# A change to a kernel

A Trainium2 kernel in raw Bass. Each change is traced through the code before it is run; then its result is given, and at the end why.

## The inputs

From the reference program:

~~~python
D_MODEL = 1024
BATCH = 1
SEQ = 128
DEPTH = 2
DEC_BATCH = 1
DEC_SEQ = 512
PAST_LEN = 256
GRID_W = 64
HEAD_DIM = 64
MIX_WIDTH = D_MODEL
GROUP_WIDTH = MIX_WIDTH // 4
GROUP_HEADS = GROUP_WIDTH // HEAD_DIM
GLA_HEADS = GROUP_HEADS
GLA_LOWRANK = 16
GLA_TAU = 16.0
GLA_CHUNK = 64
SWA_HEADS = GROUP_HEADS
SWA_KV_HEADS = 2
SWA_WINDOW = 128
SWA_BLOCK = 128
NA_HEADS = GROUP_HEADS
NA_KH = 8
NA_KW = 16
GDN_HEADS = GROUP_HEADS
GDN_CONV = 3
GDN_CHUNK = 64
D_FF = 2816
N_EXPERTS = 8
TOP_K = 2
D_FF_EXPERT = 1024
N_DENSE = (DEPTH + 1) // 2
N_MOE = DEPTH // 2
ROPE_BASE = 10000.0
CTX_BLOCK = 128
EPS = 1e-6
NEG_INF = -1e30
SWA_KV_WIDTH = SWA_KV_HEADS * HEAD_DIM
IN_SPLITS = [GROUP_WIDTH] * 4 + [GLA_LOWRANK] * 2 + [GROUP_WIDTH, SWA_KV_WIDTH, SWA_KV_WIDTH] + [GROUP_WIDTH] * 3 + [GROUP_WIDTH] * 4 + [GDN_HEADS] * 4
IN_COLS = sum(IN_SPLITS)
kernel_name = 'hybrid_parallel_heads_diffusion_step'
~~~

The reference program's inputs, by name, type and shape:

~~~text
x_prompt: float32 [1, 128, 1024]
x_sample: float32 [1, 512, 1024]
cache_swa_k: float32 [1, 2, 2, 256, 64]
cache_swa_v: float32 [1, 2, 2, 256, 64]
cache_na_k: float32 [1, 2, 4, 256, 64]
cache_na_v: float32 [1, 2, 4, 256, 64]
state_gla: float32 [1, 2, 2, 4, 64, 64]
state_gdn: float32 [1, 2, 2, 4, 64, 64]
c: float32 [1, 1024]
c_ctx: float32 [1024]
w_mod: float32 [2, 1024, 6144]
b_mod: float32 [2, 6144]
norm1_g: float32 [2, 1024]
norm2_g: float32 [2, 1024]
w_in: float32 [2, 1024, 3376]
w_out: float32 [2, 1024, 1024]
gla_wup: float32 [2, 2, 16, 256]
gla_bup: float32 [2, 2, 256]
gla_onorm: float32 [2, 64]
swa_qnorm: float32 [2, 64]
swa_knorm: float32 [2, 64]
swa_sink: float32 [2, 4]
na_qnorm: float32 [2, 64]
na_knorm: float32 [2, 64]
na_rpb: float32 [2, 4, 15, 31]
gdn_conv: float32 [2, 3, 768]
gdn_alog: float32 [2, 2, 4]
gdn_dtbias: float32 [2, 2, 4]
gdn_onorm: float32 [2, 64]
ffn_w1: float32 [1, 1024, 2816]
ffn_w3: float32 [1, 1024, 2816]
ffn_w2: float32 [1, 2816, 1024]
moe_router: float32 [1, 1024, 8]
moe_w1: float32 [1, 8, 1024, 1024]
moe_w3: float32 [1, 8, 1024, 1024]
moe_w2: float32 [1, 8, 1024, 1024]
~~~

## The kernel

This version passes the check below. Parts that the changes do not touch are left out, as marked.

~~~python
from contextlib import ExitStack
import numpy as np
import concourse.bass as bass
from concourse import mybir
F32 = mybir.dt.float32
BF16 = mybir.dt.bfloat16
F16 = mybir.dt.float16
ALU = mybir.AluOpType
ACT = mybir.ActivationFunctionType
AX = mybir.AxisListType
P = 128
D = 1024
KT = D // P
NP_TOK, NS_TOK = 128, 512
T = NP_TOK + NS_TOK
STREAMS = ((0, NP_TOK), (NP_TOK, T))
PIECES = ((0, 512), (512, T))
DEPTH = 2
L = 64
# ... lines 20 to 22 left out
FF = 2816
NE = 8
WCOL = 256
SLOT = KT * WCOL
NSLOT = 4
W_SCALE = 512.0
N_MOD, N_IN, N_OUT = 6 * D // WCOL, 12, D // WCOL
DENSE_ITEMS = FF // WCOL
EXPERT_ITEMS = 4
CAP = 128
# ... lines 33 to 37 left out
AQ, AK, AV, SMALL, AR, SQ, SK, NQ, NK, DQ, DK, DV, DR = 0, 2, 4, 6, 7, 9, 11, 12, 14, 16, 18, 20, 22
NBLK = 24
R_BETA, R_DEC = 32, (64, 96)
C_N1, C_N2, C_BMOD, C_BUP, C_AON, C_SQN, C_SKN, C_SINK, C_NQN, C_NKN, C_CONV, C_ALOG, C_DTB, C_DON, C_EPS, C_ONE, \
    C_ZERO = 0, 8, 16, 64, 68, 69, 70, 71, 75, 76, 77, 95, 96, 97, 98, 99, 100
NPAR = 101
OA, OB, OC, OD = 0, 2, 4, 6
def build(nc, A):
    with ExitStack() as ctx:
        def sb(name, shape, dt=F32):
            return ctx.enter_context(nc.sbuf_tensor(name, shape, dt))
        def sem(name):
            return ctx.enter_context(nc.semaphore(name))
        xT = sb("xT", [P, KT, T])
        hT = sb("hT", [P, KT, T])
        pj = sb("pj", [P, NBLK, T])
        vtok = sb("vtok", [P, 5, V_COLS])
        scan = sb("scan", [P, 8, T])
        ring = sb("ring", [P, NSLOT, SLOT])
        work = sb("work", [P, 20, 256])
        ident = sb("ident", [P, P])
        ones = sb("ones", [P, P])
        blk = sb("blk", [P, P])
        sel = sb("sel", [P, 4, P])
# ... lines 62 to 68 stand in the diff
        cv = sb("cv", [P, 2, V_COLS])
        st_a = [sb(f"st_a{s}", [P, 2, 2, L]) for s in range(2)]
        st_d = [sb(f"st_d{s}", [P, 2, 2, L]) for s in range(2)]
        par = sb("par", [P, DEPTH, NPAR])
        wup = sb("wup", [32, DEPTH, 4, P])
        cT = sb("cT", [P, KT, 2])
        mod = sb("mod", [P, 48, 2])
        s1 = sb("s1", [P, 2, KT, 2])
# ... lines 77 to 80 left out
        before = sb("before", [P, P], BF16)
        tokid = sb("tokid", [P, 5], F16)
        block_expert = sb("block_expert", [P, BLOCKS], mybir.dt.int32)
        ps = ctx.enter_context(nc.psum_tensor("ps", [P, 8 * 512], F32))
# ... lines 85 to 92 left out
        def pair(n):
            return ps[:, (n % 4) * 1024:(n % 4) * 1024 + T]
        def bank(n, w=512):
            return ps[:, n * 512:n * 512 + w]
# ... lines 97 to 101 left out
        def split_h(phase):
            region = pj[:, 16:24, :].rearrange("p a b -> p (a b)") if phase == "ffn" else scr
            return [x.rearrange("p (k t) -> p k t", k=KT) for x in halves(region, KT * T)]
# ... lines 105 to 117 left out
        w_used = sem("w_used")
        w_loaded += [sem(f"w_loaded{i}") for i in range(NSLOT, NRING)]
        x_loaded = [sem(f"x_loaded{i}") for i in range(2)]
# ... lines 121 to 131 stand in the diff
            gla_masked gla_copied gla_pm gla_state""".split()
        S = {n: sem(n) for n in names}
        block = ctx.enter_context(nc.Block())
        met = {"pe": 0, "dve": 0, "act": 0}
        def meet(who, eng):
            met[who] += 1
            eng.drain().then_inc(meeting, 1)
            eng.wait_ge(meeting, 3 * met[who])
        base_mod = [0, 0]
        base_in, base_out, base_ffn = [0, 0], [0, 0], [0, 0]
# ... lines 142 to 188 left out
        def split_hi(act, phase, n, shift=0, hshift=0):
            act.wait_ge(w_loaded[n % NSLOT], shift * 16 + 16 * uses(n))
            nc.scalar.mul(split_slot(phase, n)[0], ring[:, n % NSLOT, :], W_SCALE).then_inc(S["w_high"], 1)
            n_hi["act"] += 1
        def split_lo(dve, phase, n, shift=0, hshift=0):
            n_hi["dve"] += 1
            dve.wait_ge(S["w_high"], hshift + n_hi["dve"])
            nc.vector.scalar_tensor_tensor(split_slot(phase, n)[1], ring[:, n % NSLOT, :], W_SCALE,
                                           split_slot(phase, n)[0], ALU.mult, ALU.subtract).then_inc(w_used, 1)
        def split_act(act, phase):
            hi, lo = split_h(phase)
            for a in range(0, KT, 4):
                nc.scalar.copy(hi[:, a:a + 4, :], hT[:, a:a + 4, :]).then_inc(S["h_high"], 1)
        def split_dve(dve, phase):
            hi, lo = split_h(phase)
            for a in range(0, KT, 4):
                n_h["dve"] += 1
                dve.wait_ge(S["h_high"], n_h["dve"])
                nc.vector.tensor_tensor(lo[:, a:a + 4, :], hT[:, a:a + 4, :], hi[:, a:a + 4, :], ALU.subtract)
            dve.drain().then_inc(S["h_low"], 1)
        def split_pe(pe):
            n_h["pe"] += 1
            pe.wait_ge(S["h_low"], n_h["pe"])
        n_h = {"dve": 0, "pe": 0}
        def sigmoid(act, l, out, x, scale=1.0):
# ... lines 214 to 241 left out
        def mod_dve(dve, l):
# ... lines 243 to 258 left out
            for w, c in ((0, C_N1), (1, C_N2)):
                nc.vector.scalar_tensor_tensor(s1[:, w], mod[:, 24 * w + 8:24 * w + 16, :], 1.0,
                                               par[:, l, c:c + 8].unsqueeze(2).to_broadcast([P, 8, 2]),
                                               ALU.add, ALU.mult)
            meet("dve", dve)
        def mod_act(act, l):
# ... lines 265 to 312 stand in the diff
        HALF = N_PROD // 2
        vt = vtok[:, :, :].rearrange("p a b -> p (a b)")
        tail = wk[:, 2 * SLOT:2 * SLOT + T]
        gla_dl = wk[:, 2 * SLOT + T:2 * SLOT + T + 40].rearrange("p (e a) -> p e a", e=4)
# ... lines 317 to 327 left out
        def product_pe(pe, l, j):
            hp = split_h("mix")
            if j >= 2:
                pe.wait_ge(S["prod_free_a" if j % 2 else "prod_free_v"], l * HALF + j // 2)
            if j < NBLK:
                n, m = base_in[l] + j // 2, slice(j % 2 * P, j % 2 * P + P)
                pe.wait_ge(w_used, n + 1)
# ... lines 335 to 340 stand in the diff
                h, t = divmod(j - NBLK, 5)
                n, at, c1 = base_in[l] + N_IN + h, slice(t * P, t * P + P), (WCOL, V_COLS - WCOL)[h]
                pe.wait_ge(w_used, n + 1)
                w = w3k(split_slot("mix", n))
# ... lines 345 to 347 left out
            mm.then_inc(S["prod_ready"], 1)
# ... lines 349 to 353 left out
        def decay_pe(pe, l, d):
            if d == 0:
                pe.wait_ge(S["prod_free_v"], l * HALF + 1)
            else:
                pe.wait_ge(S["decay_read"], 2 * l + 1)
# ... lines 359 to 363 left out
        def decay_dve(dve, l, d):
# ... lines 365 to 369 left out
            dve.drain().then_inc(S["decay_read"], 1)
            z = zrows[:, 2 * d:2 * d + 2]
            nc.vector.scalar_tensor_tensor(z, decay[d], 2.0, z, ALU.mult, ALU.subtract).then_inc(S["decay_in"], 1)
        def decay_act(act, l):
# ... lines 374 to 376 left out
            nc.scalar.activation(gla_buf, gla_buf, ACT.Ln, bias=par[:, l, C_ONE:C_ONE + 1],
                                 scale=1.0).then_inc(S["decay_ln"], 1)
# ... lines 379 to 388 left out
        def decay_last_act(act, l):
            act.wait_ge(S["decay_scanned"], l + 1)
            for d in range(2):
                nc.scalar.activation(gla_dl[:, 2 * d:2 * d + 2], decay[d][:, :, (L - 1 if d == 0 else 0)::L], ACT.Exp,
                                     bias=par[:, l, C_ZERO:C_ZERO + 1], scale=1.0 / 16)
        rates = pj[:, SMALL, :]
# ... lines 395 to 576 left out
        def n_ln_act(act, l, i):
            act.wait_ge(S["front_sum"], 6 * l + 5 + i)
            for b in range(2):
                ins = nc.scalar.activation((vrow + [tail])[2 * i + b], pair(2 + b), ACT.Ln, bias=par[:, l, C_EPS:C_EPS + 1],
                                           scale=1.0 / L)
# ... lines 582 to 613 left out
        def conv_exp_act(act, l, q):
            act.wait_ge(S["conv_ready"], 3 * l + q + 1)
            if q == 2:
                act.wait_ge(S["conv_sq"], 2 * l + 1)
            sigmoid(act, l, CONV_E[q], pj[:, 2 * q:2 * q + 2, :]).then_inc(S["conv_exp"], 1)
        def conv_silu_dve(dve, l, q):
# ... lines 620 to 623 left out
            if q < 2:
                nc.vector.tensor_tensor(y, x, x, ALU.mult).then_inc(S["conv_sq"], 1)
        def conv_sum_pe(pe, l, q):
            pe.wait_ge(S["conv_sq"], 2 * l + q + 1)
            if q == 0:
                pe.wait_ge(S["front_ln"], 6 * l + 6)
            else:
                pe.wait_ge(S["conv_r"], 2 * l + 1)
# ... lines 632 to 634 left out
            mm.then_inc(S["conv_sum"], 1)
        def conv_norm_act(act, l, q):
            act.wait_ge(S["conv_sum"], 2 * l + q + 1)
# ... lines 638 to 641 left out
            nc.scalar.activation(r, r, ACT.Exp, bias=par[:, l, C_ZERO:C_ZERO + 1], scale=-0.5).then_inc(S["conv_r"], 1)
        def conv_norm_dve(dve, l, q):
            dve.wait_ge(S["conv_r"], 2 * l + q + 1)
# ... lines 645 to 675 stand in the diff
                if j in (1, 2):
                    decay_pe(pe, l, j - 1)
# ... lines 678 to 684 left out
                    rope_pe(pe, l, j - 16)
                if 19 <= j <= 20:
# ... lines 687 to 694 stand in the diff
                if p % 2 == 0:
                    act.wait_ge(S["prod_ready"], l * N_PROD + p)
                    dst, src = product_out(p - 1)
                    nc.scalar.mul(dst, src, 1.0 / W_SCALE).then_inc(S["prod_free_a"], 1)
# ... lines 699 to 714 left out
                if p in (23, 25):
# ... lines 716 to 724 stand in the diff
            nc.vector.memset(st_d[0][:], 0.0)
            nc.vector.memset(hT[:, OA:OA + 2, :], 0.0)
            for p in range(1, N_PROD + 1):
                if p % 2 == 1:
                    dve.wait_ge(S["prod_ready"], l * N_PROD + p)
                    dst, src = product_out(p - 1)
                    nc.vector.tensor_scalar(dst, src, 1.0 / W_SCALE, None, ALU.mult).then_inc(S["prod_free_v"], 1)
# ... lines 732 to 746 left out
                if p == 4:
# ... lines 748 to 753 stand in the diff
                    s_apply_dve(dve, l)
# ... lines 755 to 764 left out
                if p in (24, 27):
# ... lines 766 to 774 stand in the diff
            for i, ob in enumerate((OA, OD)):
                x = hT[:, ob:ob + 2, :]
                sq = nc.vector.tensor_tensor(wk[:, 2 * i * T:(2 * i + 2) * T].rearrange("p (b t) -> p b t", b=2), x, x, ALU.mult)
            sq.then_inc(S["hn_sq"], 1)
            dve.wait_ge(S["hn_r"], l + 1)
# ... lines 780 to 794 left out
        def scan_out_pe(pe, l):
            meet("pe", pe)
            pe.wait_ge(S["hn_sq"], l + 1)
# ... lines 798 to 800 left out
            mm.then_inc(S["hn_sum"], 1)
            meet("pe", pe)
        def scan_out_act(act, l):
# ... lines 804 to 806 left out
            act.wait_ge(S["hn_sum"], l + 1)
# ... lines 808 to 811 left out
            nc.scalar.activation(r, r, ACT.Exp, bias=par[:, l, C_ZERO:C_ZERO + 1], scale=-0.5).then_inc(S["hn_r"], 1)
# ... lines 813 to 832 left out
        DVE_AT, ACT_AT = interleave(DVE_EARLY, DVE_LATE), interleave(ACT_EARLY, ACT_LATE)
# ... lines 834 to 842 stand in the diff
        def gbuf(w, n, size=512):
# ... lines 844 to 873 left out
            return x.rearrange("p (n two s) -> p n two s", two=2, s=2 ** v)[:, :, which, :]
# ... lines 875 to 880 stand in the diff
                    out = ps[64 * p:64 * p + 64, 7 * 512 + 128 + 8 * a:7 * 512 + 136 + 8 * a]
                    decays = ident[64:P, 64:P].rearrange("p (d x) -> p d x", d=2)[:, :, p:p + 3:2]
                    nc.tensor.matmul(out[:, 0:4].rearrange("p (d g) -> p d g", d=2), rates[64:P, at], decays,
                                     start=True, stop=True)
                    mm = nc.tensor.matmul(out[:, 4:8], rates[:, at], ident[:, R_BETA + p:R_BETA + p + 7:2],
                                          start=True, stop=True)
            mm.then_inc(S["gdn_cols"], 1)
# ... lines 888 to 908 stand in the diff
            nc.vector.tensor_tensor(c_egb, c_egc, c_beta, ALU.mult)
        def gdn_pe(pe, l, w, x):
            K, Q, V = ((lambda h, g, at, r=r: pj[h, r + g, at]) for r in (DK, DQ, DV))
            if x == "P":
                if w >= 2:
                    gdn_wait(pe, "gdn_el", l, w - 2, "s1")
# ... lines 915 to 971 left out
        def gdn_act(act, l, w, i, late):
            zero = par[:, l, C_ZERO:C_ZERO + 1]
            x = (LATE if late else EARLY)[i]
            if x == "P":
# ... lines 976 to 985 left out
                nc.scalar.activation(gbuf(w, G_E), gbuf(w, G_E), ACT.Exp, bias=zero, scale=-1.0).then_inc(S["gdn_cp"], 1)
            elif x[0] == "U" and x != "U0":
                gdn_wait(act, "gdn_mm", l, w, x)
                nc.scalar.copy(gbuf(w, G_US), gbank(w, 0)).then_inc(S["gdn_cp"], 1)
            elif x == "W":
                gdn_wait(act, "gdn_mm", l, w, "W")
                nc.scalar.copy(gbuf(w, G_W, 1024), ps[:, (4 * (w % 2) + 2) * 512:(4 * (w % 2) + 4) * 512]).then_inc(S["gdn_cp"], 1)
            elif x == "NQ":
                gdn_wait(act, "gdn_mm", l, w, "NQ")
                nc.scalar.mul(gbuf(w, G_N), gbank(w, 0), -1.0).then_inc(S["gdn_cp"], 1)
        def level(w, v):
# ... lines 997 to 1003 stand in the diff
            ident8 = eye.unsqueeze(1).to_broadcast([P, 8, L])
            def g8(n):
                return gbuf(w, n).rearrange("p (u c) -> p u c", u=8)
            if x == "P":
# ... lines 1008 to 1017 left out
                tt(g8(G_XT), ident8, g8(G_LV0), ALU.subtract).then_inc(S["gdn_el"], 1)
            elif x == "U0":
                gdn_wait(dve, "gdn_mm", l, w, "U0")
                tt(g8(G_X), ident8, gbank(w, 0).rearrange("p (u c) -> p u c", u=8), ALU.subtract).then_inc(S["gdn_el"], 1)
            elif x[0] == "U":
# ... lines 1023 to 1025 left out
                if v < 5:
                    ins = level(w, v + 1)
                if v == 1:
# ... lines 1029 to 1032 left out
                    tt(gbuf(w, G_QK), gbuf(w, G_QK), gbuf(w, G_E), ALU.mult).then_inc(S["gdn_el"], 1)
                elif v == 2:
                    kb = gbuf(w, G_KB, 1024).rearrange("p (d g n k c) -> p d k g n c", d=2, g=2, n=2, k=2)
                    for d in range(2):
                        tt(kb[:, d, 0], gdir4(gbank(w, 3), d), gcols(c_beta, w, d), ALU.mult)
                        ins = tt(kb[:, d, 1], gdir4(gbank(w, 2), d), gcols(c_egb, w, d), ALU.mult)
                    ins.then_inc(S["gdn_el"], 1)
                elif v == 3:
                    for d in range(2):
                        ins = tt(gdir4(gbuf(w, G_KE), d), gdir4(gbank(w, 2), d), gcols(c_kec, w, d), ALU.mult)
# ... lines 1043 to 1045 left out
                else:
                    for d in range(2):
                        ins = tt(gdir(gbuf(w, G_QD), d), gdir(gbuf(w, G_QD), d), pj[:, DQ:DQ + 2, gtok(w, d)], ALU.mult)
                    ins.then_inc(S["gdn_el"], 1)
            elif x[0] == "X":
                v = int(x[1])
                gdn_wait(dve, "gdn_mm", l, w, x)
                for d in range(2):
# ... lines 1054 to 1058 left out
                    ins = tt(y, y, blocks_of(gbank(w, 1)[:, 256 + 128 * d:384 + 128 * d], v), ALU.subtract)
# ... lines 1060 to 1063 left out
            elif x[0] == "C":
# ... lines 1065 to 1068 left out
                for d in range(2):
# ... lines 1070 to 1075 left out
                    ins = tt(o, o, gbank(w, 3)[:, 2 * L * d:2 * L * d + 2 * L].rearrange("p (g c) -> p g c", g=2), ALU.add)
# ... lines 1077 to 1159 left out
        def attn_dve(dve, l):
# ... lines 1161 to 1167 left out
            def logits(u):
# ... lines 1169 to 1179 left out
                else:
                    t = x["t"] - 1
                    bias = rpb[:, x["h"], 7 - 2 * t:15 - 2 * t, :].rearrange("p m c -> p (m c)")
# ... lines 1183 to 1210 left out
        def attn_act(act, l):
# ... lines 1212 to 1217 left out
            for u in range(NU + 1):
# ... lines 1219 to 1224 left out
                if u > 0:
# ... lines 1226 to 1230 left out
                    nc.scalar.copy(ptbuf(v)[:, 0:n], ps[:, 4 * 512:4 * 512 + n]).then_inc(S["pt_copied"], 1)
# ... lines 1232 to 1235 left out
        def out_pe(pe, l):
            hp = split_h("mix")
            for d in range(KT):
                n = base_out[l] + d // 2
                pe.wait_ge(w_used, n + 1)
                if d >= 4:
                    pe.wait_ge(S["out_free"], l * KT + d - 3)
                w = w3k(split_slot("mix", n))
                m = slice(d % 2 * P, d % 2 * P + P)
                for a, b in PIECES:
                    for k in range(KT):
# ... lines 1247 to 1259 stand in the diff
                                                     xT[:, d, a:b], ALU.mult, ALU.add)
            return ins
        def out_dve(dve, l):
            split_lo(dve, "mix", base_out[l])
            split_lo(dve, "mix", base_out[l] + 1)
            for d in range(KT):
                dve.wait_ge(S["out_ready"], l * KT + d + 1)
# ... lines 1267 to 1273 stand in the diff
        lg3 = wk[:, 0:5 * NE].rearrange("p (t e) -> p t e", t=5)
        ge3 = wk[:, 64:64 + 5 * NE].rearrange("p (t e) -> p t e", t=5)
# ... lines 1276 to 1310 left out
            j = 2 * t + c
            return (ring[:, j // 2, :] if j < 8 else hf[:, 0:SLOT])[:, D * (j % 2):D * (j % 2) + D]
# ... lines 1313 to 1318 stand in the diff
            for g in range(10):
                if g == 7:
# ... lines 1321 to 1333 left out
        def router_act(act):
            def copy(g):
                act.wait_ge(S["ht_ready"], g + 1)
                nc.scalar.copy(htok[:, g // 2, 512 * (g % 2):512 * (g % 2) + 512], bank(1 + g % 7)).then_inc(S["hrow_copied"], 1)
# ... lines 1338 to 1340 left out
            nc.scalar.activation(wk[:, 64:64 + 5 * NE], wk[:, 0:5 * NE], ACT.Exp,
                                 bias=par[:, 1, C_ZERO:C_ZERO + 1]).then_inc(S["rt_exp"], 1)
            for g in range(3, 10):
                copy(g)
        def router_dve(dve):
            tt, ts = nc.vector.tensor_tensor, nc.vector.tensor_scalar
# ... lines 1347 to 1370 left out
            blocks, base, end, t0 = (small[:, 32 + NE * j:40 + NE * j] for j in range(4))
# ... lines 1372 to 1581 left out
        def moe_act(act):
# ... lines 1583 to 1605 left out
            for t in range(5):
                act.wait_ge(y_back[t], 32)
                nc.scalar.activation(ybuf(t, 0), ybuf(t, 0), ACT.Identity, bias=par[:, 1, C_ZERO:C_ZERO + 1],
                                     scale=gates[:, t:t + 1]).then_inc(S["y_scaled"], 1)
# ... lines 1610 to 1613 left out
        def hid_dve(dve, q):
            dve.wait_ge(S["hd_high"], q + 1)
            hi, lo = (x.rearrange("p c s -> p (c s)") for x in hid_buf(q))
            nc.vector.tensor_tensor(lo, bank(6 + q % 2)[:, 0:256], hi, ALU.subtract).then_inc(S["hd_low"], 1)
        def moe_dve(dve):
# ... lines 1619 to 1639 left out
            for t in range(5):
# ... lines 1641 to 1646 left out
                nc.vector.tensor_tensor(y, y, xtok[:, t, :], ALU.add).then_inc(S["y_summed"], 1)
        def act_buf(i):
# ... lines 1649 to 1663 stand in the diff
        def down_pe(pe, n, item, q0):
            pe.wait_ge(w_used, n + 1)
            pe.wait_ge(S["hid_ready"], 2 * item + 2)
            w = w3k(split_slot("ffn", n), 2)
            hid = act_buf(item)
            for d in range(KT):
                q = q0 + d
                pe.wait_ge(S["f_free"], q - 3)
# ... lines 1672 to 1676 left out
        def up_act(act, item, q0):
            for c in range(2):
# ... lines 1679 to 1682 left out
                sigmoid(act, 0, pj[:, 12 + c, :], pair(q), 1.0 / W_SCALE).then_inc(S["f_exp"], 1)
        def up_dve(dve, item, q0):
            hi, lo = act_buf(item)
            for c in range(2):
# ... lines 1687 to 1689 left out
                nc.vector.scalar_tensor_tensor(e, pair(q), 1.0 / W_SCALE, e, ALU.mult,
                                               ALU.mult).then_inc(S["f_free"], 1)
                dve.drain()
                dve.wait_ge(S["f_ready"], q + 2)
                nc.vector.scalar_tensor_tensor(e, pair(q + 1), 1.0 / W_SCALE, e, ALU.mult,
                                               ALU.mult).then_inc(S["f_free"], 1)
                dve.drain()
# ... lines 1697 to 1706 stand in the diff
                split(n, None)
            up(0, 0, 0)
            split(4, 4)
            for i in range(DENSE_ITEMS):
# ... lines 1711 to 1722 left out
                    down(i, q, 2 + 3 * i)
# ... lines 1724 to 1741 stand in the diff
            return [("ffn", base_ffn[l] + n) for n in range(2)] if l == 0 else []
        def moe_sp(sp):
# ... lines 1744 to 1747 left out
            sp.wait_ge(w_used, base_ffn[1])
# ... lines 1749 to 1808 left out
        def _(pool):
            for l in range(DEPTH):
# ... lines 1811 to 1814 left out
                pool.wait_ge(S["proj_done"], l + 1)
# ... lines 1816 to 1828 left out
        def _(pe):
            pe.wait_ge(c_loaded, 32)
            meet("pe", pe)
# ... lines 1832 to 1838 stand in the diff
                attn_pe(pe, l)
                split_pe(pe)
                out_pe(pe, l)
                norm_pe(pe, 2 * l + 1)
                if l == 1:
# ... lines 1844 to 1850 stand in the diff
            act.wait_ge(c_loaded, 32)
            nc.scalar.preload_act_table_set("natural_log_exp_and_others")
            nc.scalar.activation(cE[:], cT[:], ACT.Exp, bias=par[:, 0, C_ZERO:C_ZERO + 1], scale=-1.0)
            meet("act", act)
            for l in range(DEPTH):
# ... lines 1856 to 1875 stand in the diff
            dve.wait_ge(c_loaded, 32)
            meet("dve", dve)
            nc.vector.tensor_scalar(cE[:], cE[:], 1.0, None, ALU.add)
# ... lines 1879 to 1883 left out
            for l in range(DEPTH):
# ... lines 1885 to 1892 stand in the diff
                in_dve(dve, l)
# ... lines 1894 to 1897 left out
                attn_dve(dve, l)
# ... lines 1899 to 1910 stand in the diff
    def bits(m):
        return (m * 0x3F80).astype(np.uint16)
# ... lines 1913 to 1915 left out
    sel = np.zeros((P, 4, P))
# ... lines 1917 to 1934 left out
    c["incl"] = np.broadcast_to(inc[:, :, None, :], (P, 2, 2, L))
    lv = []
    for s in (1, 2, 4, 8, 16, 32):
# ... lines 1938 to 1944 stand in the diff
    cs = np.clip(col - 8, 0, L - 16)
    m = ((col[None, :] >= cs[:, None]) & (col[None, :] < cs[:, None] + 16))[f]
    c["nmask"] = np.stack([m * 1.0, np.where(m, 0.0, NEG)], 1)
# ... lines 1948 to 1987 left out
    par = np.zeros((P, DEPTH, NPAR), f32)
# ... lines 1989 to 2046 left out
    return tuple(np.ascontiguousarray(a) for a in out)
~~~

## The check

Each version is built for the chip and then run in the instruction-level simulator with its race detector on. The run must end, and the outputs must be finite and agree with the reference within bounds. A version can fail by a data race, a semaphore race, a deadlock, NaN or inf, wrong values, a read of memory that it has not written, or a refusal by the build. The simulator fills memory that was never written with NaN and refuses most reads of bytes that still belong to an earlier tile. The race detector takes semaphore waits and drains, with what follows from them, as order. Queue order serves between TensorE's matmuls and transposes, except in the row-tile case below; on another engine it does not order a compute instruction's write after an earlier compute instruction's read, whatever the distance. It also counts as data races, when nothing orders them, two engines on one PSUM bank and 32-partition quadrant, reads included; two matmuls from different row tiles of one tiling mode into one bank and quadrant; and two Pool instructions in which different Q7 cores both read or both write the same 16 partitions, the cores being counted from each operand's start partition. A wait on an engine's compute instruction covers its earlier compute instructions. Most reads of SBUF or PSUM bytes last written under another tensor's name are refused, padding included.

## Change 1, to the kernel above

~~~diff
--- before.py
+++ after.py
@@ -62,7 +62,8 @@
         rot = sb("rot", [P, P])
         cmask = sb("cmask", [P, 2, T], BF16)
         incl = sb("incl", [P, 2, 2, L], BF16)
-        lvl = sb("lvl", [P, 6, 2, 2, L], BF16)
+        lvl = sb("lvl", [P, 6, 2, L], BF16)
+        gcol_sb = sb("gcol_sb", [P, 384])
         swamask = sb("swamask", [P, 3 * P])
         nmask = sb("nmask", [P, 2, L])
         ck = sb("ck", [P, 3, PAST])
@@ -121,11 +122,12 @@
         y_back = [sem(f"y_back{i}") for i in range(5)]
         meeting = sem("meeting")
         names = """front_sq front_sum front_r decay_ready decay_read decay_in decay_ln blocks_ready ht_ready
+            sq_ready sq_free xs_ready hi_ready hk_ready
             m_high m_used m_done s_ready e_ready t_ready hd_high hd_low xt_ready xg_high xg_low
             y_free y_stored oh_ready tab_mm tab_ready xk_mm xk_free diag_ready rt_logits rt_shift rt_exp rt_chosen
             rt_rank slots_ready hrow_copied hrow_stored y_scaled y_summed c_padded row_in row_exp row_scanned
-            spread_ready spread_free_v spread_free_a conv_sq conv_sum conv_r ssq_in ssq_out rstd_ready
-            normed_v prod_ready prod_free_v prod_free_a hn_sq hn_sum hn_r w_high h_high h_low proj_done
+            spread_ready spread_free_v spread_free_a conv_sq conv_sum conv_r ssq_out rstd_ready
+            prod_ready prod_free_v prod_free_a hn_sq hn_sum hn_r w_high h_high h_low proj_done
             conv_ready conv_exp gate_exp rope_ready rope_out sc_ready lg_ready p_ready pn_ready pt_ready
             pt_copied pv_ready pv_free mixer_a_done mixer_d_done rpb_loaded out_ready out_free f_ready
             f_free f_exp hid_ready out_stored states_out new_kv cache_in attn_done gdn_cols gdn_cols_in gdn_cols_ex gdn_mm gdn_el gdn_cp front_ln rope_free decay_scanned gla_exp gla_front gla_pf
@@ -265,48 +267,67 @@
             for _ in range(4):
                 meet("act", act)
         rstd = wk[:, 2 * SLOT:2 * SLOT + T]
-        def norm_dve(dve, call, early):
+        def sq_buf(call, k):
+            return pj[:, 14 + k % 2, :] if call == 2 else hT[:, k % 2, :]
+        def ssq(call):
+            return hT[:, 7 if call == 2 else 2, :]
+        def square_act(act, call, k):
+            if k >= 2:
+                act.wait_ge(S["sq_free"], KT * call + k - 1)
+            nc.scalar.activation(sq_buf(call, k), xT[:, k, :], ACT.Square, bias=par[:, 0, C_ZERO:C_ZERO + 1],
+                                 scale=1.0).then_inc(S["sq_ready"], 1)
+        def square_sum_dve(dve, call, k):
+            dve.wait_ge(S["sq_ready"], KT * call + k + 1)
+            if k == 0:
+                ins = nc.vector.tensor_copy(ssq(call), sq_buf(call, 0))
+            else:
+                dve.wait_ge(S["sq_free"], KT * call + k)
+                ins = nc.vector.tensor_tensor(ssq(call), ssq(call), sq_buf(call, k), ALU.add)
+            ins.then_inc(S["sq_free"], 1)
+        def norm_pe(pe, call):
+            pe.wait_ge(S["sq_free"], KT * (call + 1))
+            for a, b in PIECES:
+                mm = nc.tensor.matmul(pair(0)[:, a:b], ones[:, :], ssq(call)[:, a:b], start=True, stop=True)
+            mm.then_inc(S["ssq_out"], 1)
+        def norm_act(act, call, l, before_it, after_it):
             w = call % 2
-            for k in range(0, KT, 2):
-                nc.vector.tensor_tensor(hT[:, k:k + 2, :], xT[:, k:k + 2, :], xT[:, k:k + 2, :],
-                                        ALU.mult).then_inc(S["ssq_in"], 1)
-            for phase, n in early:
-                split_lo(dve, phase, n)
-            dve.wait_ge(S["rstd_ready"], call + 1)
-            for k in range(0, KT + 2, 2):
-                if k < KT:
-                    nc.vector.tensor_tensor(hT[:, k:k + 2, :], xT[:, k:k + 2, :],
-                                            rstd.unsqueeze(1).to_broadcast([P, 2, T]), ALU.mult).then_inc(S["normed_v"], 1)
-                if k > 0:
-                    dve.wait_ge(S["normed_v"], call * (KT // 2) + k // 2)
-                    for s, (a, b) in enumerate(STREAMS):
-                        nc.vector.tensor_scalar(hT[:, k - 2, a:b], hT[:, k - 2, a:b], s1[:, w, k - 2, s:s + 1],
-                                                mod[:, 24 * w + k - 2, s:s + 1], ALU.mult, ALU.add)
-            meet("dve", dve)
-        def norm_pe(pe, call):
-            for k in range(KT):
-                if k % 2 == 0:
-                    pe.wait_ge(S["ssq_in"], call * (KT // 2) + k // 2 + 1)
-                for a, b in PIECES:
-                    mm = nc.tensor.matmul(pair(0)[:, a:b], ones[:, :], hT[:, k, a:b],
-                                          start=(k == 0), stop=(k == KT - 1))
-            mm.then_inc(S["ssq_out"], 1)
-            meet("pe", pe)
-        def norm_act(act, call, l, early):
-            w = call % 2
-            for phase, n in early:
+            for phase, n in before_it:
                 split_hi(act, phase, n)
             act.wait_ge(S["ssq_out"], call + 1)
             nc.scalar.activation(rstd, pair(0), ACT.Ln, bias=par[:, l, C_EPS:C_EPS + 1], scale=1.0 / D)
             act.drain()
             nc.scalar.activation(rstd, rstd, ACT.Exp, bias=par[:, l, C_ZERO:C_ZERO + 1],
                                  scale=-0.5).then_inc(S["rstd_ready"], 1)
-            for k in range(1, KT, 2):
-                act.wait_ge(S["normed_v"], call * (KT // 2) + k // 2 + 1)
+            out = hT if call == 3 else split_h("ffn" if w else "mix")[0]
+            for k in range(KT):
+                act.wait_ge(S["xs_ready"], KT * call + k + 1)
                 for s, (a, b) in enumerate(STREAMS):
-                    nc.scalar.activation(hT[:, k, a:b], hT[:, k, a:b], ACT.Identity,
-                                         bias=mod[:, 24 * w + k, s:s + 1], scale=s1[:, w, k, s:s + 1])
-            meet("act", act)
+                    ins = nc.scalar.activation(out[:, k, a:b], hT[:, k, a:b], ACT.Identity,
+                                               bias=mod[:, 24 * w + k, s:s + 1], scale=1.0)
+                ins.then_inc(S["hi_ready"], 1)
+            for phase, n in after_it:
+                split_hi(act, phase, n)
+        def norm_dve(dve, call, before_it, after_it):
+            w = call % 2
+            for phase, n in before_it:
+                split_lo(dve, phase, n)
+            dve.wait_ge(S["rstd_ready"], call + 1)
+            hi, lo = split_h("ffn" if w else "mix")
+            for k in range(KT + 1):
+                if k < KT:
+                    for s, (a, b) in enumerate(STREAMS):
+                        ins = nc.vector.scalar_tensor_tensor(hT[:, k, a:b], xT[:, k, a:b], s1[:, w, k, s:s + 1], rstd[:, a:b],
+                                                             ALU.mult, ALU.mult)
+                    ins.then_inc(S["xs_ready"], 1)
+                if k > 0 and call < 3:
+                    dve.wait_ge(S["hi_ready"], KT * call + k)
+                    for s, (a, b) in enumerate(STREAMS):
+                        ins = nc.vector.scalar_tensor_tensor(lo[:, k - 1, a:b], hT[:, k - 1, a:b],
+                                                             mod[:, 24 * w + k - 1, s:s + 1], hi[:, k - 1, a:b],
+                                                             ALU.add, ALU.subtract)
+                    ins.then_inc(S["hk_ready"], 1)
+            for phase, n in after_it:
+                split_lo(dve, phase, n)
         ORDER = (SMALL, AQ, AQ + 1, AK, AK + 1, AV, AV + 1, SQ, SQ + 1, SK, NQ, NQ + 1, NK, NK + 1,
                  DQ, DQ + 1, DK, DK + 1, DV, DV + 1, AR, AR + 1, DR, DR + 1)
         N_PROD = NBLK + 10
@@ -335,6 +356,8 @@
                 w = w3k(split_slot("mix", n))
                 for a, b in PIECES:
                     for k in range(KT):
+                        if j == 0 and a == 0:
+                            pe.wait_ge(S["hk_ready"], 2 * KT * l + k + 1)
                         mm = mm3(pair(j % 2)[:, a:b], [x[:, k, m] for x in w], [x[:, k, a:b] for x in hp],
                                  k == 0, k == KT - 1)
             else:
@@ -645,31 +668,30 @@
             for b in (2 * q, 2 * q + 1):
                 x = pj[:, DQ + b, :]
                 nc.vector.scalar_tensor_tensor(x, x, L ** -0.5 if q == 0 else 1.0, cv_t(b), ALU.mult, ALU.mult)
-        def spread_pe(pe, l):
-            pe.wait_ge(S["prod_free_v"], HALF * (l + 1))
-            pe.wait_ge(S["prod_free_a"], HALF * (l + 1))
-            pe.wait_ge(S["conv_r"], 2 * l + 2)
-            pe.wait_ge(S["row_scanned"], l + 1)
-            for n in range(2):
-                if n:
-                    pe.wait_ge(S["spread_free_v"], 4 * l + 2)
-                    pe.wait_ge(S["spread_free_a"], 4 * l + 2)
-                for j in range(4):
-                    r, rows_ = (R_BETA, 8) if n == 0 else (R_DEC[j // 2], 4)
-                    for a, b in PIECES:
-                        mm = nc.tensor.matmul(pair(j)[:, a:b], sel[r:r + rows_, j, :], rates[r:r + rows_, a:b],
-                                              start=True, stop=True)
-                mm.then_inc(S["spread_ready"], 1)
-            pe.wait_ge(S["spread_free_v"], 4 * l + 4)
-            pe.wait_ge(S["spread_free_a"], 4 * l + 4)
+        SPREADS = ((R_DEC[0], 4, 0), (R_DEC[1], 4, 2), (R_BETA, 8, 0), (R_BETA, 8, 2))
+        def spread_pe(pe, l, n):
+            if n == 0:
+                pe.wait_ge(S["conv_r"], 2 * l + 2)
+            elif n == 1:
+                pe.wait_ge(S["prod_free_v"], HALF * (l + 1))
+                pe.wait_ge(S["prod_free_a"], HALF * (l + 1))
+            else:
+                pe.wait_ge(S["spread_free_v"], 4 * l + n - 1)
+                pe.wait_ge(S["spread_free_a"], 4 * l + n - 1)
+            r, rows_, j0 = SPREADS[n]
+            for j in range(2):
+                for a, b in PIECES:
+                    mm = nc.tensor.matmul(pair(j + (0 if n % 2 else 2))[:, a:b], sel[r:r + rows_, j0 + j, :], rates[r:r + rows_, a:b],
+                                          start=True, stop=True)
+            mm.then_inc(S["spread_ready"], 1)
         def spread_dve(dve, l, n):
-            dve.wait_ge(S["spread_ready"], 2 * l + n + 1)
-            for j in range(0, 4, 2):
-                nc.vector.tensor_copy(scan[:, 4 - 4 * n + j, :], pair(j)).then_inc(S["spread_free_v"], 1)
+            if n == 0:
+                dve.wait_ge(S["prod_ready"], (l + 1) * N_PROD)
+            dve.wait_ge(S["spread_ready"], 4 * l + n + 1)
+            nc.vector.tensor_copy(scan[:, 2 * n, :], pair(0 if n % 2 else 2)).then_inc(S["spread_free_v"], 1)
         def spread_act(act, l, n):
-            act.wait_ge(S["spread_ready"], 2 * l + n + 1)
-            for j in range(1, 4, 2):
-                nc.scalar.copy(scan[:, 4 - 4 * n + j, :], pair(j)).then_inc(S["spread_free_a"], 1)
+            act.wait_ge(S["spread_ready"], 4 * l + n + 1)
+            nc.scalar.copy(scan[:, 2 * n + 1, :], pair(1 if n % 2 else 3)).then_inc(S["spread_free_a"], 1)
         def in_pe(pe, l):
             for j in range(N_PROD):
                 product_pe(pe, l, j)
@@ -687,8 +709,14 @@
                     n_sum_pe(pe, l, j - 19)
                 if j in (22, 24):
                     conv_sum_pe(pe, l, (j - 22) // 2)
-            spread_pe(pe, l)
-            cols_pe(pe, l)
+                if j == 6:
+                    cols_pe(pe, l)
+                if j == 30:
+                    spread_pe(pe, l, 0)
+            for n in range(1, 4):
+                spread_pe(pe, l, n)
+            pe.wait_ge(S["spread_free_v"], 4 * l + 4)
+            pe.wait_ge(S["spread_free_a"], 4 * l + 4)
             meet("pe", pe)
         def in_act(act, l):
             for p in range(1, N_PROD + 1):
@@ -716,9 +744,10 @@
                     conv_norm_act(act, l, (p - 23) // 2)
                 if p in (20, 21, 23):
                     conv_exp_act(act, l, {20: 0, 21: 1, 23: 2}[p])
-            spread_act(act, l, 0)
-            spread_act(act, l, 1)
-            cols_act(act, l)
+                if p == 9:
+                    cols_act(act, l)
+            for n in range(4):
+                spread_act(act, l, n)
             meet("act", act)
         def in_dve(dve, l):
             nc.vector.memset(st_a[0][:], 0.0)
@@ -748,6 +777,8 @@
                     rates_scan_dve(dve, l)
                 if p == 6:
                     decay_scan_dve(dve, l)
+                if p == 7:
+                    cols_dve(dve, l)
                 if p == 11:
                     s_square_dve(dve, l)
                 if p == 16:
@@ -766,9 +797,8 @@
                     conv_norm_dve(dve, l, (p - 24) // 3)
             nc.vector.memset(hT[:, OD:OD + 2, :], 0.0)
             dve.drain().then_inc(S["new_kv"], 1)
-            spread_dve(dve, l, 0)
-            spread_dve(dve, l, 1)
-            cols_dve(dve, l)
+            for n in range(4):
+                spread_dve(dve, l, n)
             meet("dve", dve)
         def scan_out_dve(dve, l):
             meet("dve", dve)
@@ -834,9 +864,8 @@
         def gdn_wait(eng, kind, l, w, name):
             at = {"gdn_mm": PE_AT, "gdn_el": DVE_AT, "gdn_cp": ACT_AT}[kind]
             eng.wait_ge(S[kind], l * len(at) + at[w, name])
-        csb = pj[:, 0, 0:80]
-        c_gc, c_end, c_last, c_beta, c_egc, c_kec, c_gl, c_egb = (pj[:, SMALL, 256 + 40 * j:296 + 40 * j] for j in range(8))
-        eye = pj[:, SMALL, 576:576 + L]
+        c_gc, c_end, c_last, c_beta, c_egc, c_kec, c_gl, c_egb = (gcol_sb[:, 40 * j:40 * j + 40] for j in range(8))
+        eye = gcol_sb[:, 320:320 + L]
         wave_b = [work[:, :, :].rearrange("p a b -> p (a b)"), hT[:, OB:OB + 4, :].rearrange("p a b -> p (a b)")]
         wave_a = ring[:, :, :].rearrange("p a b -> p (a b)")
         (G_E, G_QD, G_AT, G_LV0, G_LV1, G_X, G_XT, G_US, G_W, _, G_KB, _, G_QK, G_KE, G_N) = range(15)
@@ -875,6 +904,12 @@
         def blocks_of(x, v):
             return x.rearrange("p (n s) -> p n s", s=2 ** v)
         def cols_pe(pe, l):
+            pe.wait_ge(S["row_scanned"], l + 1)
+            pe.wait_ge(S["decay_read"], 2 * l + 2)
+            for j in range(4):
+                end = L - 1 if j < 2 else 0
+                nc.tensor.matmul(bank(7)[:, 208 + 10 * j:218 + 10 * j], sel[64:P, j, :], rates[64:P, end::L],
+                                 start=True, stop=True)
             for a in range(10):
                 at = slice(a * L, a * L + L)
                 for p in range(2):
@@ -888,21 +923,17 @@
         def cols_dve(dve, l):
             tt = nc.vector.tensor_tensor
             dve.wait_ge(S["gdn_cols"], l + 1)
-            nc.vector.tensor_copy(csb, ps[:, 7 * 512 + 128:7 * 512 + 208])
             tt(eye, incl[:, 0, 0], incl[:, 1, 0], ALU.mult)
-            dve.wait_ge(S["spread_free_a"], 4 * l + 4)
-            last = c_last.rearrange("p (a e) -> p e a", e=4)
-            nc.vector.tensor_copy(last[:, 0:2], scan[:, 0:2, L - 1::L])
-            nc.vector.tensor_copy(last[:, 2:4], scan[:, 2:4, 0::L])
-            dve.drain()
-            cs = csb.rearrange("p (a e) -> p a e", e=8)
+            last = bank(7)[:, 208:248].rearrange("p (e a) -> p a e", e=4)
+            nc.vector.tensor_copy(c_last.rearrange("p (a e) -> p a e", e=4), last)
+            cs = bank(7)[:, 128:208].rearrange("p (a e) -> p a e", e=8)
             nc.vector.tensor_copy(c_gc.rearrange("p (a e) -> p a e", e=4), cs[:, :, 0:4])
             nc.vector.tensor_copy(c_beta.rearrange("p (a e) -> p a e", e=4), cs[:, :, 4:8])
-            tt(c_end.rearrange("p (a e) -> p a e", e=4), c_last.rearrange("p (a e) -> p a e", e=4), cs[:, :, 0:4], ALU.subtract)
-            dve.drain().then_inc(S["gdn_cols_in"], 1)
+            dve.drain()
+            tt(c_end, c_last, c_gc, ALU.subtract).then_inc(S["gdn_cols_in"], 1)
         def cols_act(act, l):
             act.wait_ge(S["gdn_cols_in"], l + 1)
-            nc.scalar.activation(pj[:, SMALL, 416:536], pj[:, SMALL, 256:376], ACT.Exp,
+            nc.scalar.activation(gcol_sb[:, 160:280], gcol_sb[:, 0:120], ACT.Exp,
                                  bias=par[:, l, C_ZERO:C_ZERO + 1]).then_inc(S["gdn_cols_ex"], 1)
         def cols_end_dve(dve, l):
             dve.wait_ge(S["gdn_cols_ex"], l + 1)
@@ -997,7 +1028,7 @@
             tt = nc.vector.tensor_tensor
             return tt(gbuf(w, (G_LV0, G_LV1)[v % 2]).rearrange("p (d u c) -> p d u c", d=2, u=4),
                       gbuf(w, G_AT).rearrange("p (d u c) -> p d u c", d=2, u=4),
-                      lvl[:, v, :, 0, :].unsqueeze(2).to_broadcast([P, 2, 4, L]), ALU.mult)
+                      lvl[:, v, :, :].unsqueeze(2).to_broadcast([P, 2, 4, L]), ALU.mult)
         def gdn_dve(dve, l, w, i, late):
             tt = nc.vector.tensor_tensor
             x = (LATE if late else EARLY)[i]
@@ -1247,13 +1278,15 @@
                         mm = mm3(pair(d)[:, a:b], [x[:, k, m] for x in w], [x[:, k, a:b] for x in hp],
                                  k == 0, k == KT - 1)
                 mm.then_inc(S["out_ready"], 1)
-            meet("pe", pe)
         def out_act(act, l):
-            for i in range(N_OUT):
-                if i >= 2:
-                    act.wait_ge(S["out_ready"], l * KT + 2 * (i - 1))
-                split_hi(act, "mix", base_out[l] + i)
-            meet("act", act)
+            split_hi(act, "mix", base_out[l])
+            split_hi(act, "mix", base_out[l] + 1)
+            for d in range(KT):
+                if d in (1, 3):
+                    act.wait_ge(S["out_ready"], l * KT + d + 1)
+                    split_hi(act, "mix", base_out[l] + 2 + d // 2)
+                act.wait_ge(S["out_free"], l * KT + d + 1)
+                square_act(act, 2 * l + 1, d)
         def residual(d, src, g):
             for s, (a, b) in enumerate(STREAMS):
                 ins = nc.vector.scalar_tensor_tensor(xT[:, d, a:b], src[:, a:b], mod[:, g + d, s:s + 1],
@@ -1267,7 +1300,9 @@
                 residual(d, pair(d), 16).then_inc(S["out_free"], 1)
                 if d % 2 and d // 2 + 2 < N_OUT:
                     split_lo(dve, "mix", base_out[l] + d // 2 + 2)
-            meet("dve", dve)
+                if d:
+                    square_sum_dve(dve, 2 * l + 1, d - 1)
+            square_sum_dve(dve, 2 * l + 1, KT - 1)
         flat = pj[:, :, :].rearrange("p a b -> p (a b)")
         vt = vtok[:, :, :].rearrange("p a b -> p (a b)")
         hf = hT[:, :, :].rearrange("p a b -> p (a b)")
@@ -1313,6 +1348,8 @@
         def router_pe(pe):
             for t in range(5):
                 for k in range(KT):
+                    if t == 0:
+                        pe.wait_ge(S["hi_ready"], 3 * KT + k + 1)
                     mm = nc.tensor.matmul(ps[:, t * NE:(t + 1) * NE], hT[:, k, t * P:(t + 1) * P], rt[:, k, :],
                                           start=(k == 0), stop=(k == KT - 1))
             mm.then_inc(S["rt_logits"], 1)
@@ -1649,15 +1686,18 @@
             return w3k(halves(pj[:, 8 + 2 * (i % 2):10 + 2 * (i % 2), :].rearrange("p a b -> p (a b)"), 2 * T), 2)
         def up_pe(pe, n, q0):
             hp = split_h("ffn")
-            pe.wait_ge(w_used, n + 2)
             w = [w3k(split_slot("ffn", n + i)) for i in range(2)]
             for c in range(2):
                 for i in range(2):
                     q = q0 + 2 * c + i
                     if q >= 4:
                         pe.wait_ge(S["f_free"], q - 3)
+                    if c == 0:
+                        pe.wait_ge(w_used, n + i + 1)
                     for a, e in PIECES:
                         for k in range(KT):
+                            if q == 0 and a == 0:
+                                pe.wait_ge(S["hk_ready"], KT + k + 1)
                             mm = mm3(pair(q)[:, a:e], [x[:, k, c * P:(c + 1) * P] for x in w[i]],
                                      [x[:, k, a:e] for x in hp], k == 0, k == KT - 1)
                     mm.then_inc(S["f_ready"], 1)
@@ -1697,10 +1737,15 @@
                 nc.vector.tensor_copy(hi[:, c, :], e)
                 dve.drain()
                 nc.vector.tensor_tensor(lo[:, c, :], e, hi[:, c, :], ALU.subtract).then_inc(S["hid_ready"], 1)
+        Q_LAST = 12 * DENSE_ITEMS - 8
         def down_dve(dve, q0):
             for d in range(KT):
                 dve.wait_ge(S["f_ready"], q0 + d + 1)
                 residual(d, pair(q0 + d), 40).then_inc(S["f_free"], 1)
+                if q0 == Q_LAST and d:
+                    square_sum_dve(dve, 2, d - 1)
+            if q0 == Q_LAST:
+                square_sum_dve(dve, 2, KT - 1)
             dve.drain()
         def ffn(up, down, split):
             for n in range(2, 4):
@@ -1724,18 +1769,18 @@
         def ffn_pe(pe, l):
             b = base_ffn[l]
             ffn(lambda i, q, n: up_pe(pe, b + n, q), lambda i, q, n: down_pe(pe, b + n, i, q), lambda *a: None)
-            meet("pe", pe)
         def ffn_dve(dve, l):
             ffn(lambda i, q, n: up_dve(dve, i, q), lambda i, q, n: down_dve(dve, q),
                 lambda n, after: split_lo(dve, "ffn", base_ffn[l] + n))
-            meet("dve", dve)
         def ffn_act(act, l):
             def split(n, after):
                 if after is not None:
                     act.wait_ge(S["f_ready"], after)
                 split_hi(act, "ffn", base_ffn[l] + n)
             ffn(lambda i, q, n: up_act(act, i, q), lambda *a: None, split)
-            meet("act", act)
+            for d in range(KT):
+                act.wait_ge(S["f_free"], Q_LAST + d + 1)
+                square_act(act, 2, d)
         def early_in(l):
             return [("mix", base_in[l] + n) for n in range(2)]
         def early_ffn(l):
@@ -1832,7 +1877,6 @@
             for l in range(DEPTH):
                 mod_pe(pe, l)
                 norm_pe(pe, 2 * l)
-                split_pe(pe)
                 in_pe(pe, l)
                 gdn_all_pe(pe, l)
                 scan_out_pe(pe, l)
@@ -1844,7 +1888,6 @@
                     router_pe(pe)
                     moe_pe(pe)
                 else:
-                    split_pe(pe)
                     ffn_pe(pe, l)
         @block.scalar
         def _(act):
@@ -1856,20 +1899,20 @@
                 mod_act(act, l)
                 if l == 0:
                     act.wait_ge(consts_loaded, 16 * N_CONST)
-                norm_act(act, 2 * l, l, early_in(l))
-                split_act(act, "mix")
+                    for k in range(KT):
+                        square_act(act, 0, k)
+                norm_act(act, 2 * l, l, early_in(l)[0:1], early_in(l)[1:2])
                 in_act(act, l)
                 gdn_all_act(act, l)
                 scan_out_act(act, l)
                 attn_act(act, l)
                 split_act(act, "mix")
                 out_act(act, l)
-                norm_act(act, 2 * l + 1, l, early_ffn(l))
+                norm_act(act, 2 * l + 1, l, early_ffn(l)[0:1], early_ffn(l)[1:2])
                 if l == 1:
                     router_act(act)
                     moe_act(act)
                 else:
-                    split_act(act, "ffn")
                     ffn_act(act, l)
         @block.vector
         def _(dve):
@@ -1885,8 +1928,9 @@
                 mod_dve(dve, l)
                 if l == 0:
                     dve.wait_ge(consts_loaded, 16 * N_CONST)
-                norm_dve(dve, 2 * l, early_in(l))
-                split_dve(dve, "mix")
+                    for k in range(KT):
+                        square_sum_dve(dve, 0, k)
+                norm_dve(dve, 2 * l, early_in(l)[0:1], early_in(l)[1:2])
                 dve.drain().then_inc(S["proj_done"], 1)
                 if l > 0:
                     dve.wait_ge(S["states_out"], 80 * l)
@@ -1899,12 +1943,11 @@
                 split_dve(dve, "mix")
                 out_dve(dve, l)
                 dve.wait_ge(S["states_out"], 80 * (l + 1))
-                norm_dve(dve, 2 * l + 1, early_ffn(l))
+                norm_dve(dve, 2 * l + 1, early_ffn(l)[0:1], early_ffn(l)[1:2])
                 if l == 1:
                     router_dve(dve)
                     moe_dve(dve)
                 else:
-                    split_dve(dve, "ffn")
                     ffn_dve(dve, l)
 N_CONST = 16
 def constants():
@@ -1938,7 +1981,7 @@
         fwd = ((b // s) % 2 == 1) & (a // s == b // s - 1)
         bwd = ((a // s) % 2 == 1) & (b // s == a // s - 1)
         lv.append(np.stack([fwd, bwd], 1))
-    c["lvl"] = np.broadcast_to(np.stack(lv, 1)[:, :, :, None, :], (P, 6, 2, 2, L))
+    c["lvl"] = np.stack(lv, 1)
     q, k = i[:, None], np.arange(3 * P)[None, :] - P
     c["swamask"] = np.where(abs(q - k) <= P, 0.0, NEG)
     col = np.arange(L)
~~~

### Trace

1. Hunks in order.
 - `lvl` drops a dimension; `gcol_sb [P,384]` is new.
 - Names: adds `sq_ready sq_free xs_ready hi_ready hk_ready`, removes `ssq_in normed_v`.
 - Norms: ACT squares, DVE sums, one PE matmul pair into `pair(0)`; hi/lo are produced in the norm. Its `meet` goes.
 - `product_pe` j=0 waits on `hk_ready`.
 - Spreads: four half-steps in pairs 2,3 / 0,1 into `scan[2n]`, `scan[2n+1]`.
 - `cols_*` move to j=6, p=7, p=9; bank 7 columns 208:248 are new.
 - `out_*`: meets go, squares are interleaved.
 - `router_pe` waits on `hi_ready`; `up_pe` on `hk_ready` and later `w_used`.
 - `down_dve`/`ffn_act` make the squares of call 2; ffn meets go.
 - Main streams lose two splits per layer; the `lvl` constant is reshaped.

2. Space. Old `lvl`: 6·2·2·64·2 = 3072 B; new: 1536 B. `gcol_sb` is 384·4 = 1536 B. The sum is unchanged. `np.stack(lv, 1)` has the shape [P,6,2,L], and `lvl[:, v, :, :]` gives [P,2,L] before the broadcast. Closed for the printed user.

3. Square counters. The calls run 0,1,2,3, each with 8 increments of `sq_ready` and `sq_free`. For call 1, k=0 sums at `sq_ready` ≥ 9 and raises `sq_free` to 9; k=1 waits for 9, which orders its read of `ssq`. Square k=2 waits `sq_free` ≥ 9, so buffer 0 has been read. k=7 waits for 14, the sum of k=5, also buffer 1. PE waits for 16. The increments of `sq_free` come from DVE alone, so no wait on it can be met by a foreign increment.

4. Can `out_act` and `out_dve` block each other? DVE at d=1 does residual 1, then `split_lo` of weight 2, then sum 0. ACT does square 0 after `out_free` 1, then at d=1 waits `out_ready` 2, splits weight 2 and squares 1. At d=2 ACT needs sum 0, which DVE issues before residual 2. At d=3 both take weight 3 after `out_ready` 4. PE at d=4 needs `out_free` 1 and weight 2. At d=7 only sums 6 and 7 remain. No cycle.

5. hT reuse in call 1. Square 0 writes `hT[:,0]`, read earlier by `split_act` and `split_dve`. The chain is `h_high`, the DVE drain with `h_low`, PE, `out_ready`, `out_free`, ACT. Ordered. `hT[:,2]` as `ssq` follows the DVE drain and DVE's wait on `h_high`.

6. PSUM without the out meet. `norm_pe` writes banks 0,1; residual d=4 reads them. `sq_free` = 8(call+1) is DVE's last sum, after all residuals, so the read is covered. Early ffn splits follow `out_free` 8 on ACT and `out_ready` 8 on DVE, so PE has finished with the mix halves.

7. The norm itself. DVE's xs write to `hT[:,0:2]` follows its own earlier reads: `rstd_ready` comes after `ssq_out`, after the last `sq_free`. ACT reads after `xs_ready`; DVE reads hT and hi after `hi_ready`, which also orders its own xs write. Arithmetic: `(x*s1)*rstd`, hi = fp16(that + mod), lo = (that + mod) − hi. This matches the old split. Call 3 writes hT in place and DVE makes no lo.

8. `hk_ready` values. Calls 0,1,2 give 1..8, 9..16, 17..24. Products wait 2·8·l+k+1: 1..8, then 17..24. `up_pe` waits 9..16 at q=0. The router waits `hi_ready` 25..32. All agree. The wait sits only in the first piece, and the later pieces follow on PE.

9. hT memset in `in_dve`. ACT's reads are covered by the last `hi_ready` wait, DVE's by the drain before `proj_done`. `h_low` is now raised once per layer and `split_pe` called once per layer, before `out_pe`. These counts agree.

10. Does `cols_pe` at j=6 deadlock? Product j=6 already needed `prod_free_v` ≥ 3, so DVE has passed p=5 and with it `rates_scan_dve` at p=4. `decay_read` 2l+2 comes from `decay_dve`; its call is left out, but the scan of the decays is at p=6 and product 7, needed by p=7, is already issued. `cols_dve` at p=7 waits for these matmuls. ACT at p=9 waits on `gdn_cols_in`.

11. Column content. The new matmul contracts partitions 64..127 of `sel[64:P, j]`, where the old spread took 4 rows at `R_DEC[j // 2]`. The result needs zeros in the other direction's rows. `sel` starts as `np.zeros`; its filling is left out. Columns 208+10j+a, viewed "(e a) -> a e", give e=j; `end` is 63 for j<2 and 0 otherwise, as the old scan slices. All groups that `in_pe` issues in bank 7 are single start/stop matmuls, and `first_mm` clears bits, not data, as the Trainium skill's PSUM page says.

12. Column buffers. c_gc 0, c_end 40, c_last 80, c_beta 120, c_egc 160, c_kec 200, c_gl 240, c_egb 280, eye 320:384. Exp of 0:120 into 160:280 matches the old 256:376 into 416:536. The drain stands before `c_end`, which no longer mixes PSUM and SBUF. Every DVE read here has one PSUM input.

13. Bank 7 sharing. The decay reads are drained before `decay_read`. DVE's p=7 reads precede `s_square_dve` at p=11, whose signal would gate a later sum into bank 7. The bodies of those sums are left out.

14. Spread overwriting the hi/lo halves. Step n=0 is issued at j=30 while products still read `split_h("mix")`, if `scr` lies in `scan`. DVE's copy waits `prod_ready` (l+1)·34. ACT's loop ends at p=34, which waits for the same value. PSUM: n=0 follows `conv_r` 2l+2; n=1 follows both `prod_free` totals; n=2 waits 4l+1 and n=3 waits 4l+2. Row tiles 64, 96, 32, 32 meet in one bank only after these waits. Destinations: decays 0..3, betas 4..7, as before.

15. FFN end. 11 items use 132 values of q, and the last down starts at 124 = `Q_LAST`. Square d waits `f_free` 125+d. pj 14,15 lie outside the printed ffn regions (8..13, 16..23). `up_pe` needs weight n+i before its own products only; c=1 reuses both.

16. Removed ffn meet before `mod_pe` of layer 1. Could its first matmul hit a bank that a last residual still reads? `mod_pe` and its opening are left out; the printed `mod_act` has four meets. `down_dve` ends with a drain, so DVE's later writes are safe against its own earlier reads. The PE side cannot be decided from printed lines. Meets are removed on all three engines alike, so 3·met still balances.

17. Weighing. No printed line yields a fault. The riskiest new access is the spread into `scan` under running products, closed by `dve.wait_ge(S["prod_ready"], (l + 1) * N_PROD)` and ACT's p=34 wait. Residual doubt lies in the head of `mod_pe` and in the filling of `sel`; a fault there would most likely be a PSUM race. The forecast is a pass.

Verdict before the run: it passes the check (chance of passing: 72 in 100).

### Result

The version passed the check. It also gave the right result on a Trainium2 chip.

## Why change 1 passed

A near version failed with a data race:

~~~text
PsumBankConflict: PSUM bank conflict (core 0): PE WRITE(ps) and the earlier PE WRITE(ps) both use PSUM bank 7, partitions 0-31, and nothing orders them: the earlier instruction is PE instruction #542 and engine PE is only synchronized with PE instructions through #444. PSUM collision: two Tensor Engine matmuls from different row tiles (stationary operands at SBUF partitions 64 and 96, tiling mode 32x128) write the same PSUM bank quadrant (partitions 0-127 and 0-127) without ordering. The PE array runs different row tiles of one tiling mode concurrently; on trn2 this is NRT error 1004 (PSUM_COLLISION) at 4 or more fp32 columns per matmul and silently wrong sums at 1-2 columns.
[cut]
~~~

From that version to this one:

~~~diff
--- before.py
+++ after.py
@@ -908,6 +908,6 @@
             pe.wait_ge(S["decay_read"], 2 * l + 2)
             for j in range(4):
-                r, end = R_DEC[j // 2], (L - 1 if j < 2 else 0)
-                nc.tensor.matmul(bank(7)[:, 208 + 10 * j:218 + 10 * j], sel[r:r + 4, j, :], rates[r:r + 4, end::L],
+                end = L - 1 if j < 2 else 0
+                nc.tensor.matmul(bank(7)[:, 208 + 10 * j:218 + 10 * j], sel[64:P, j, :], rates[64:P, end::L],
                                  start=True, stop=True)
             for a in range(10):
~~~

The weakest place is the new block in `cols_pe`. Four matmuls write ten fp32 columns each, at 208 to 247 of bank 7, with no wait between them. The deciding rule is in the message and the PSUM page of the Trainium skill: matmuls from different row tiles of one tiling mode must not write one bank and quadrant unordered. Queue order does not help there.

The line that keeps it right is `nc.tensor.matmul(bank(7)[:, 208 + 10 * j:218 + 10 * j], sel[64:P, j, :], rates[64:P, end::L],`. All four take the same 64 rows, so they form one row tile. The following matmuls into bank 7 use `rates[64:P, at]`, the same rows, or `rates[:, at]`, all 128 rows.

The near version used `sel[r:r + 4, j, :]` with r from `R_DEC[j // 2]`. That gives row tiles 64 for j = 0, 1 and 96 for j = 2, 3. The message names stationary operands at partitions 64 and 96, mode 32x128, in bank 7; the pair is therefore one j below 2 and one from 2 up, likely j = 1 and 2. At ten columns the message and the skill give error 1004; the near version on a chip is not run. The wider contraction also needs zeros in `sel` outside the wanted rows. Its filling is left out, but the right result is consistent with that.

The trace in hindsight. The forecast was right. No step decided the row-tile question: step 11 saw "partitions 64..127" where the old spread took 4 rows, but tested only the `sel` zeros, the column layout and `first_mm`. Step 14 raised row tiles for the spreads alone, and the waits on `spread_free_v` and `spread_free_a` close them.

Step 1 is false: "Main streams lose two splits per layer". Layer 0 loses two, layer 1 only the "mix" one. Step 12 is false in two places. `c_end` "no longer mixes PSUM and SBUF" has it wrong, since the old `cs` was a view of `csb`, in SBUF, so it mixed nothing before. "Every DVE read here has one PSUM input" is wrong too, since the `eye` and `c_end` instructions read SBUF alone. Neither slip bears on the result. The other recounted numbers hold, 14 in step 3 and 124 in step 15 among them.

Steps 10, 11, 13, 14 and 16 rested in part on left-out lines: the call of `decay_dve`, the filling of `sel`, the sums' bodies, the place of `scr`, the head of `mod_pe`. The pass shows that no fault was met in them.

To carry over. When a change moves small-contraction matmuls together into one PSUM bank, work out each stationary operand's start partition and row count. Different row tiles of one tiling mode on the same bank and quadrant need a wait or an explicit drain between them, or operands that share one row tile with zeros in the unwanted rows.
